# Windowed attention and gated delta layer with product-key expert lookup

A Trainium2 kernel in raw Bass, and a series of changes to it. Each change is traced through the code, then its result is given.

The kernel handles the sequence in blocks of 128 rows: block 0 is written out ahead of the loops, and later blocks run in `Fori` loops on each engine, apart from the last, which the tensor, scalar and vector engines have written out after theirs. SP loads weight chunks, most of them through the two buffers `chunk[0]` and `chunk[1]`, while the chunks in `KEPT` stay in SBUF; in block 0 the slots of `ring` serve as extra chunk buffers. The tensor, scalar and vector engines run `mix(n)` (attention, delta rule, output projection and expert selection), and at each `mark` in it they do some of the previous block's expert pairs, whose rows Pool gathers into `ring`. Explicit semaphores order everything: `chunk_used` counts consumed chunks, `gathered` and `added` guard the ring slots, and `rows_staged`, `sums_read` and `out_ready` hand whole blocks on. `Signal.at(n, k)` turns a block number and a count within the block into a threshold.

## The inputs

The reference program's inputs, by name, type and shape:

~~~text
x: float32 [1, 1024, 1024]
positions: int32 [1, 1024]
w_in: float32 [1024, 2824]
attn_sinks: float32 [8]
conv_w: float32 [4, 1536]
a_log: float32 [4]
dt_bias: float32 [4]
dn_norm_g: float32 [128]
w_out: float32 [1024, 1024]
ln1_g: float32 [1024]
ln1_b: float32 [1024]
peer_w_query: float32 [1024, 2048]
peer_sub_keys: float32 [8, 2, 128, 128]
peer_u: float32 [16384, 1024]
peer_v: float32 [16384, 1024]
ln2_g: float32 [1024]
ln2_b: float32 [1024]
~~~

## The kernel

This version passes the check below. Parts that the changes do not touch are left out, as marked.

~~~python
import math
from contextlib import ExitStack
import numpy as np
import concourse.bass as bass
from concourse import mybir
from concourse.alu_op_type import AluOpType as ALU
ACT = mybir.ActivationFunctionType
AX = mybir.AxisListType
F32, I32, U32 = mybir.dt.float32, mybir.dt.int32, mybir.dt.uint32
P = 128
SEQ, D = 1024, 1024
NB = SEQ // P
KT = D // P
HEADS, KV, HD = 8, 2, 64
GROUP = HEADS // KV
HALF = HD // 2
DH, DK = 4, 128
CHUNK = 64
TAPS = 4
PH, KEYS, TOPK = 8, 128, 16
LISTS = 2 * PH
SLOTS = PH * TOPK
ALPHA = 2.0 ** 0.25
LN_EPS, RMS_EPS, L2_EPS = 1e-5, 1e-6, 1e-6
NEG = -1e30
LOWEST = -3e38
W = 256
IN_CHUNKS = (HEADS * HD + 2 * KV * HD + 4 * DH * DK) // W
OUT_CHUNKS = D // W
Q_CHUNKS = LISTS * P // W
CHUNKS = IN_CHUNKS + OUT_CHUNKS + Q_CHUNKS
RING = 8
PAIRS = SLOTS // 2
SPAN = P // 2
STAGED = 112
DIAGS = 4
KEPT = (0, 1, IN_CHUNKS, IN_CHUNKS + 1)
STREAMED = [c for c in range(CHUNKS) if c not in KEPT]
EARLY = 2 + RING * 2 * D // (KT * W)
TWO_PI = (6.28125, 2029.0 / 2 ** 20, 2 * math.pi - 6.28125 - 2029.0 / 2 ** 20)
CONSTS = {}
_at = 0
for _name, _width in (("ident", P), ("one", 1), ("upto", P), ("strict", P), ("same16", P), ("off32", P),
                      ("off64", P), ("same64", P), ("band", 2 * P), ("iota", TOPK),
                      ("freq", HALF), ("eps_ln", 1), ("eps_rms", 1), ("eps_l2", 1), ("ln_qscale", 1),
                      ("halves", P // 2)):
    CONSTS[_name] = (_at, _at + _width)
    _at += _width
CONST_COLS = _at
def constants():
    i, j = np.arange(P)[:, None], np.arange(P)[None, :]
    same = lambda w: (i // w) == (j // w)
# ... lines 53 to 61 left out
        "band": np.where((c > i) & (c <= i + P), 0.0, NEG),
        "iota": row(np.arange(TOPK)),
        "freq": row(np.float32(10000.0) ** (-np.arange(HALF, dtype=np.float32) / np.float32(HALF))),
        "eps_ln": full(LN_EPS), "eps_rms": full(RMS_EPS), "eps_l2": full(L2_EPS),
        "ln_qscale": full(math.log(DK ** -0.5)),
        "halves": (i % SPAN) == np.arange(SPAN)[None, :],
    }
    return np.concatenate([np.asarray(parts[k], np.float32) for k in CONSTS], axis=1)
STEPS = dict(
    rope=1, gates=1, taps1=1, scores=2, taps2=1, softmax=1, turn_p=1, att_o=2,
    norms=2, decay=2, kk=1, aT=1, pow2=2, pow4=2, pow8=1, prod3=1, turn32=2, merge32=1, turn64=1,
    merge64=1, solve=2, ws0=1, kv0=2, ws1=1, kv1=1, dn=2, o_T=1, out0=2, out1=1, x1_T=1, qu0=1,
    top0=1, more0=1, sel0=1, rest0=1, pick0=1, top1=1, more1=1, sel1=1, rest1=1, pick1=1,
    top2=1, more2=1, sel2=1, rest2=1, pick2=1, top3=1, more3=1, sel3=1, rest3=1, pick3=1,
)
NEXT_IN = ("more1", "sel1", "rest1", "pick1", "top2", "more2", "sel2", "rest2", "pick2", "top3", "more3")
AFTER_IN = ("sel3", "rest3", "pick3")
assert 2 * sum(STEPS.values()) >= STAGED + RING
class Marks:
    def __init__(self, pairs=None, behind={}):
        self.names, self.pairs, self.behind, self.done = list(STEPS), pairs, behind, 0
    def __call__(self, name):
        assert self.names.pop(0) == name
        if self.pairs:
            self.pairs(self.done, self.done + STEPS[name])
            self.done += STEPS[name]
        if name in self.behind:
            self.behind[name]()
class Signal:
    def __init__(self, sem, per_block, before):
        self.sem, self.per_block, self.before = sem, per_block, before
    def at(self, n, k):
        assert k + self.before > 0
        return self.sem, n * self.per_block + (k + self.before)
def build(nc, io):
    ctx = ExitStack()
    with ctx:
        def sb(name, cols, dt=F32, parts=P):
            return ctx.enter_context(nc.sbuf_tensor(name, [parts, cols], dt))
        def sem(name):
            return ctx.enter_context(nc.semaphore(name))
        def signal(name, per_block=1, before=0):
            return Signal(sem(name), per_block, before)
        bank = [ctx.enter_context(nc.psum_tensor(f"bank{i}", [P, 512], F32)) for i in range(6)]
        expert_sum = [ctx.enter_context(nc.psum_tensor(f"expert_sum{i}", [P, 512], F32)) for i in range(2)]
        const = sb("const", CONST_COLS)
        C = {k: const[:, a:b] for k, (a, b) in CONSTS.items()}
# ... lines 109 to 121 left out
        LN_ROWS = slice(HD, HD + 8)
        v_rows = sb("v_rows", 2 * KV * HD)
        conv_in = sb("conv_in", 3 * DH * (P + TAPS - 1))
        chunk = [sb(f"chunk{i}", KT * W) for i in range(2)]
        ring = sb("ring", RING * 2 * D)
        kept = sb("kept", len(KEPT) * KT * W)
        conv = sb("conv", 3 * DH * P)
        z = sb("z", DH * DK)
# ... lines 130 to 134 left out
        gate_used = sb("gate_used", SLOTS)
        expert_used = sb("expert_used", SLOTS, U32)
        small = sb("small", 216)
        tiles = 18
# ... lines 139 to 142 left out
        def tile(i, k=1):
            return arena[:, i * 512:(i + k) * 512] if i < tiles else conv[:, (i - tiles) * 512:(i - tiles + k) * 512]
        def by_head(ap, h=DH):
            return ap.rearrange("p (h c) -> p h c", h=h)
        def col(i, k=1):
            return small[:, i:i + k]
        def over_cols(ap, k):
            return ap.unsqueeze(2).to_broadcast([P, ap.shape[1], k])
        def over_heads(ap, h):
            return ap.unsqueeze(1).to_broadcast([P, h, ap.shape[1]])
        S_BETA, S_EB, S_AX, S_NX, S_MN, S_SP, S_G, S_GC, S_GL, S_EGC, S_BG, S_KD = (4 * i for i in range(12))
        S_MAX, S_NMAX, S_SUM, S_SNK, S_DEN, S_RIN = (48 + 8 * i for i in range(6))
        S_SS, S_VE, S_LN, S_R, S_T = (96 + 4 * i for i in range(5))
        S_LN1, S_OUT = 120, 200
        S_GM, S_GS, S_GR = 160, 168, 176
        S_RT = 184
        setup_in = sem("setup_in")
        late_in = sem("late_in")
        first_staged = sem("first_staged")
        kept_in = [sem(f"kept_in{i}") for i in range(len(KEPT))]
        early_in = [sem(f"early_in{i}") for i in range(EARLY)]
        passed = sem("passed")
# ... lines 165 to 246 left out
        chosen = signal("chosen", 2, before=1)
        gathered = [signal(f"gathered{i}", 16 * len(range(i, SLOTS, RING))) for i in range(RING)]
        dotted = signal("dotted", SLOTS)
        gelued = signal("gelued", PAIRS)
        weighted = signal("weighted", SLOTS)
        rows_staged = signal("rows_staged", 1, before=1)
        diag_ready = signal("diag_ready", SLOTS)
        added = signal("added", SLOTS, before=RING)
        sums_read = signal("sums_read", 1, before=1)
        out_ready = signal("out_ready", 1, before=2)
        staged = signal("staged", 2)
        stored = signal("stored", 16, before=32)
        DVE_STEPS, ACT_STEPS, LN_STEPS = 91, 6, 7
# ... lines 260 to 268 left out
        vrows = v_rows[:, :].rearrange("p (s c) -> p s c", s=2)
        ring3 = ring[:, :].rearrange("p (r c) -> p r c", r=RING)
        A_ROT, A_T = 16, 10
        A_QT = 8
        A_P, A_PT = 0, 4
        A_ATT = 2
        att = arena[:, A_ATT * 512:(A_ATT + 2) * 512]
        A_SQ = 12
# ... lines 277 to 279 left out
        A_Z, A_TT, A_U, A_WT, A_VN = A_N2, A_N2T, A_N4, A_N4T, A_N8
        A_N, A_O = A_UG, A_DD
        A_QP, A_S, A_CAND, A_HOT, A_BEST = 0, 4, 8, 12, 14
        best = [arena[:, (A_BEST * 512 + i * LISTS * TOPK):(A_BEST * 512 + (i + 1) * LISTS * TOPK)] for i in range(3)]
        best_v, best_i, best_if = best[0], best[1].bitcast(U32), best[2]
        top = [arena[:, (A_BEST + 2) * 512 + i * SLOTS:(A_BEST + 2) * 512 + (i + 1) * SLOTS] for i in range(6)]
        top_v, top_p, pos_hi, pos_lo, pos_u, pos_v = top[0], top[1].bitcast(U32), top[2], top[3], top[4].bitcast(U32), top[5].bitcast(U32)
        rot = arena[:, A_ROT * 512:A_ROT * 512 + 640].rearrange("p (h c) -> p h c", c=HD)
        rtmp = [arena[:, A_T * 512 + 320 * i:A_T * 512 + 320 * (i + 1)].rearrange("p (h c) -> p h c", c=HALF)
# ... lines 289 to 292 left out
        def kept_chunk(c):
            i = KEPT.index(c)
            return kept[:, i * KT * W:(i + 1) * KT * W]
        def early_place(s):
            i = s % EARLY
            return chunk[i][:, :] if i < 2 else ring[:, (i - 2) * KT * W:(i - 1) * KT * W]
        def alone(eng):
            eng.sem_inc(passed, 1)
        @block.sync
        def _(sp):
# ... lines 303 to 307 left out
            for c in range(1, CHUNKS):
                if c == IN_CHUNKS:
                    sp.dma_start(x1[:, :], io["x"][0]).then_inc(x_loaded.sem, 16)
                if c in KEPT:
                    sp.dma_start(kept_chunk(c), io["weights"][c]).then_inc(kept_in[KEPT.index(c)], 16)
                    continue
                s = STREAMED.index(c)
                if s >= EARLY:
                    sp.wait_ge(*chunk_used.at(0, STREAMED[s - EARLY] + 1))
                sp.dma_start(early_place(s), io["weights"][c]).then_inc(early_in[s % EARLY], 16)
            for i in range(2):
                sp.sem_inc(chunk_in[i].sem, chunk_in[i].per_block)
            with sp.Fori(1, NB) as n:
                sp.wait_ge(*o_T.at(n - 1, 2))
                alone(sp)
                sp.dma_start(xT[:, :], io["xT"][bass.ds(n, 1), :, :].rearrange("n p c -> (n p) c")).then_inc(xT_in.sem, 16)
                for s, c in enumerate(STREAMED):
                    if c == IN_CHUNKS + 2:
                        sp.wait_ge(*rows_staged.at(n, 0))
                        alone(sp)
                        sp.dma_start(x1[:, :], io["x"][bass.ds(n, 1), :, :].rearrange("n p c -> (n p) c")).then_inc(x_loaded.sem, 16)
                    sp.wait_ge(*chunk_used.at(n, STREAMED[s - 2] + 1 if s > 1 else 0))
                    alone(sp)
                    sp.dma_start(chunk[s % 2][:, :], io["weights"][c]).then_inc(chunk_in[s % 2].sem, 16)
            sp.wait_ge(*stored.at(NB, 0))
        def ring_free(j):
            before = j - RING if j >= RING else (SLOTS - 1 - (SLOTS - 1 - j) % RING) - SLOTS
            return before + 1
        def arrived(j):
            return 16 * (j // RING + 1)
        @block.gpsimd
        def _(pool):
            def gathers(n, first=0):
                for j in range(first, SLOTS):
                    if j in (first, STAGED):
                        pool.wait_ge(*staged.at(n, 1 + (j == STAGED)))
                        alone(pool)
                    pool.wait_ge(*added.at(n, ring_free(j)))
                    gather(j)
            def gather(j):
                alone(pool)
                pool.indirect_dma_start(
                    out=ring[:, (j % RING) * 2 * D:(j % RING + 1) * 2 * D], out_offset=None, in_=io["uv"],
                    in_offset=bass.IndirectOffsetOnAxis(ap=expert_used[:, j:j + 1], axis=0),
                ).then_inc(gathered[j % RING].sem, 16)
            pool.wait_ge(first_staged, 1)
            for j in range(RING):
                pool.wait_ge(*chunk_used.at(0, 1 + max(c for s, c in enumerate(STREAMED) if s % EARLY == 2 + j)))
                gather(j)
            gathers(0, RING)
            with pool.Fori(1, NB) as n:
                gathers(n)
        @block.tensor
        def _(pe):
# ... lines 362 to 367 left out
            def use_chunk(n, c, early):
                if c in KEPT:
                    if early:
                        pe.wait_ge(kept_in[KEPT.index(c)], 16)
                    return kept_chunk(c).rearrange("p (k c) -> p k c", k=KT)
                s = STREAMED.index(c)
                if early:
                    pe.wait_ge(early_in[s % EARLY], 16 * (s // EARLY + 1))
                    return early_place(s).rearrange("p (k c) -> p k c", k=KT)
                pe.wait_ge(*chunk_in[s % 2].at(n, 16 * (s // 2 + 1)))
                return ch[s % 2]
            def tokens_out(n, c, out, act, early):
                w = use_chunk(n, c, early)
                for k in range(KT):
                    mm = pe.matmul(out, act[:, k, :], w[:, k, :], start=(k == 0), stop=(k == KT - 1))
                mm.then_inc(chunk_used.sem, 1)
            def channels_out(n, c, outs, act, early):
                w = use_chunk(n, c, early)
                for i, out in enumerate(outs):
                    for k in range(KT):
                        mm = pe.matmul(out, w[:, k, i * P:(i + 1) * P], act[:, k, :], start=(k == 0), stop=(k == KT - 1))
                mm.then_inc(chunk_used.sem, 1)
            def each_head(out, lhsT, rhs):
                for h in range(DH):
                    hs = slice(h * P, (h + 1) * P)
                    mm = pe.matmul(out[:, hs], lhsT[:, hs], rhs[:, hs], start=True, stop=True)
                return mm
            def turn_each(out, in_, k=4, parts=P):
                for h in range(k):
                    mm = pe.transpose(out[:, h * P:(h + 1) * P], in_[:, h * P:(h + 1) * P], ident)
                return mm
            pe.sem_inc(chunk_used.sem, 1)
            pe.sem_inc(added.sem, RING)
            def ln_row(banks, row, done):
                for i in range(2):
                    k = HD + 2 * row + i
                    mm = pe.matmul(banks[i][:, :], ident[LN_ROWS, k:k + 1].to_broadcast([8, P]), k_keys[LN_ROWS, :], start=True, stop=True)
                mm.then_inc(done.sem, 1)
            def in_chunk(n, c, early=False):
                if c == 0:
                    pe.wait_ge(*xT_in.at(n, 16))
                    tokens_out(n, 0, bank[5][:, 0:W], xTv, early)
                if c == 1:
                    tokens_out(n, 1, bank[5][:, W:2 * W], xTv, early)
                if c == 2:
                    if early:
                        pe.wait_ge(setup_in, setup)
                    for k in range(KT):
                        pe.matmul(bank[3][:, W:W + 2 * DH], xTv[:, k, :], ba[:, k, :], start=(k == 0), stop=(k == KT - 1))
                    tokens_out(n, 2, bank[3][:, 0:W], xTv, early)
                if 3 <= c < 9:
                    t, i = (c - 3) // 2, (c - 3) % 2
                    if c == 5:
                        pe.wait_ge(*att_copied.at(n, 1))
                    if c == 7:
                        pe.wait_ge(*att_copied.at(n, 2))
                    channels_out(n, c, [bank[(4, 5, 3)[t]][:, (2 * i + j) * P:(2 * i + j + 1) * P] for j in range(2)], xTv, early)
                if c >= 9:
                    pe.wait_ge(*conv_copied.at(n, 1))
                    tokens_out(n, c, bank[4][:, (c - 9) * W:(c - 8) * W], xTv, early)
            def mix(n, mark, early=False, onward=True):
                pe.wait_ge(*roped.at(n, 2))
                alone(pe)
                for h in range(HEADS):
                    mm = pe.transpose(bank[h // 4][0:HD, (h % 4) * P:(h % 4 + 1) * P], rot[:, h, :], ident)
                mm.then_inc(att_T.sem, 1)
                pe.wait_ge(*out_ready.at(n, -1))
                alone(pe)
                for g in range(KV):
                    mm = pe.transpose(bank[2][0:HD, g * P:(g + 1) * P], rot[:, HEADS + g, :], ident)
                mm.then_inc(att_T.sem, 1)
                mark("rope")
                mark("gates")
                mark("taps1")
                pe.wait_ge(*att_Tc.at(n, 3))
                pe.wait_ge(*z_copied.at(n, 1))
                pe.wait_ge(*conv_copied.at(n, 3))
                for h in range(HEADS):
                    mm = pe.matmul(bank[2 + h // 2][:, (h % 2) * 2 * P:(h % 2 + 1) * 2 * P],
                                   arena[0:HD, A_QT * 512 + h * P:A_QT * 512 + (h + 1) * P], keysT[:, h // GROUP, :],
                                   start=True, stop=True)
                    if h % 2:
                        mm.then_inc(scored.sem, 1)
# ... lines 451 to 515 left out
                mark("prod3")
                for m, (e, b) in enumerate(((A_E32, (5, 0, 1)), (A_E64, (3, 4, 5)))):
                    if m == 0:
                        pe.wait_ge(*prod_added.at(n, 3))
                    else:
                        pe.wait_ge(*merged.at(n, 1))
                    each_head(bank[b[0]], tile(e), tile(A_R)).then_inc(turn.sem, 1)
# ... lines 523 to 534 left out
                for c in range(2):
                    rows = slice(c * CHUNK, (c + 1) * CHUNK)
                    if c == 0:
                        pe.wait_ge(*state_new.at(n, 0))
                    else:
                        pe.wait_ge(*state_new.at(n, 1))
                        pe.wait_ge(*o_copied.at(n, 1))
# ... lines 542 to 565 left out
                for c in range(OUT_CHUNKS):
                    tokens_out(n, IN_CHUNKS + c, bank[3 + c // 2][:, (c % 2) * W:(c % 2 + 1) * W], oTv, early)
                    if c % 2:
                        mark(f"out{c // 2}")
# ... lines 570 to 573 left out
                pe.wait_ge(*x1_Tc.at(n, 2))
                def query_chunks(i):
                    if i >= 2:
                        pe.wait_ge(*queries_c.at(n, i - 1))
                    for c in (2 * i, 2 * i + 1):
                        b = bank[i % 2]
                        channels_out(n, IN_CHUNKS + OUT_CHUNKS + c, [b[:, (2 * (c % 2) + j) * P:(2 * (c % 2) + j + 1) * P] for j in range(2)], oTv, early)
                def score_keys(i):
                    pe.wait_ge(*queries_c.at(n, i + 1))
                    if i:
                        pe.wait_ge(*key_scores_c.at(n, i))
                    for j in range(4):
                        l = 4 * i + j
                        mm = pe.matmul(bank[2][:, j * P:(j + 1) * P], arena[:, (A_QP + i % 2) * 512 + j * P:(A_QP + i % 2) * 512 + (j + 1) * P],
                                       sk[:, l, :], start=True, stop=True)
                    mm.then_inc(key_scores.sem, 1)
                query_chunks(0)
                score_keys(0)
                mark("qu0")
                query_chunks(1)
                mark("top0")
                score_keys(1)
                mark("more0")
                query_chunks(2)
                mark("sel0")
                score_keys(2)
                mark("rest0")
                query_chunks(3)
                mark("pick0")
                score_keys(3)
                mark("top1")
                for c, name in enumerate(NEXT_IN):
                    if onward:
                        in_chunk(n + 1, c)
                    mark(name)
                for name in AFTER_IN:
                    mark(name)
            def experts(n, last):
                for q in range(taken[0], last):
                    if q == 0:
                        pe.wait_ge(*sums_read.at(n, 0))
                    for j in (2 * q, 2 * q + 1):
                        pe.wait_ge(*gathered[j % RING].at(n, arrived(j)))
                    pe.wait_ge(*diag_ready.at(n, 2 * q + 2))
                    for i in range(2):
                        for c in range(2):
                            j = 2 * q + c
                            mm = pe.matmul(expert_sum[i][c * SPAN:(c + 1) * SPAN, :],
                                           diag[:, (j % DIAGS) * SPAN:(j % DIAGS + 1) * SPAN],
                                           ring3[:, j % RING, D + i * 512:D + (i + 1) * 512],
                                           start=(q == 0), stop=(q == PAIRS - 1), tile_position=(0, c * SPAN))
                            if i == 1:
                                mm.then_inc(added.sem, 1)
                taken[0] = last
            def second_norm_rows(n, onward):
                pe.wait_ge(*key_scores_c.at(n, 4))
                if onward:
                    pe.wait_ge(*conv_copied.at(n + 1, 3))
                    pe.wait_ge(*z_copied.at(n + 1, 1))
                ln_row(LN2_G, 2, ln2_rows)
                ln_row(LN2_B, 3, ln2_rows)
            taken = [0]
            for c in range(IN_CHUNKS):
                in_chunk(0, c, early=True)
            mix(0, Marks(), early=True)
            with pe.Fori(1, NB - 1) as n:
# ... lines 640 to 643 left out
            taken[0] = 0
            mix(NB - 1, Marks(lambda a, b: experts(NB - 2, b - 1)), onward=False)
            second_norm_rows(NB - 1, False)
            experts(NB - 2, PAIRS)
            taken[0] = 0
            experts(NB - 1, RING)
            pe.wait_ge(*out_ready.at(NB - 2, 1))
            second_norm_rows(NB - 1, False)
            experts(NB - 1, PAIRS)
        @block.scalar
        def _(act):
            steps = [0]
            def then(n, ins):
                steps[0] += 1
                ins.then_inc(act_done.sem, 1)
                act.wait_ge(*act_done.at(n, steps[0]))
# ... lines 660 to 669 left out
            def conv_part(n, t):
                act.wait_ge(*chunk_used.at(n, 5 + 2 * t))
                if t == 0:
                    act.wait_ge(*conv_tail.at(n, 0))
                act.copy(conv3[:, DH * t:DH * (t + 1), TAPS - 1:TAPS - 1 + P], by_head(bank[(4, 5, 3)[t]][:, :])).then_inc(conv_copied.sem, 1)
            def first_taps(n, tiles):
                for t in tiles:
                    act.wait_ge(*conv_copied.at(n, t // DH + 1))
                    act.activation(convo[:, t, :], conv3[:, t, 0:P], ACT.Copy, scale=conv_w[:, t * TAPS:t * TAPS + 1]).then_inc(tap0.sem, 1)
            def in_out(n, c):
                if c == 1:
                    act.wait_ge(*chunk_used.at(n, 2))
                    act.copy(att[:, 0:512], bank[5][:, :]).then_inc(att_copied.sem, 1)
                if c == 2:
                    act.wait_ge(*chunk_used.at(n, 3))
                    act.copy(att[:, 512:776], bank[3][:, 0:264]).then_inc(att_copied.sem, 1)
                if c in (4, 6, 8):
                    conv_part(n, c // 2 - 2)
                    first_taps(n, range(DH * (c // 2 - 2), DH * (c // 2 - 1)))
                if c == 10:
                    act.wait_ge(*chunk_used.at(n, IN_CHUNKS))
                    act.copy(z[:, :], bank[4][:, :]).then_inc(z_copied.sem, 1)
            def mix(n, mark, onward=True):
# ... lines 693 to 745 left out
                mark("aT")
                for k, (dst, b) in enumerate(((A_N2, 1), (A_N2T, 3), (A_N4, 4), (A_N4T, 5), (A_N8, 1))):
                    act.wait_ge(*sq.at(n, k + 1))
                    act.copy(tile(dst), bank[b][:, :]).then_inc(sq_copied.sem, 1)
                    if k in (1, 3, 4):
                        mark({1: "pow2", 3: "pow4", 4: "pow8"}[k])
                mark("prod3")
                for k, (dst, b) in enumerate(((A_Z, 5), (A_TT, 0), (A_Z, 3), (A_TT, 4))):
                    act.wait_ge(*turn.at(n, k + 1))
                    act.copy(tile(dst), bank[b][:, :]).then_inc(turn_copied.sem, 1)
                    if k % 2:
                        mark(("turn32", "turn64")[k // 2])
                        mark(("merge32", "merge64")[k // 2])
                for k, (dst, b) in enumerate(((A_U, 0), (A_WT, 1))):
                    act.wait_ge(*solved.at(n, k + 1))
                    act.copy(tile(dst), bank[b][:, :]).then_inc(solved_copied.sem, 1)
# ... lines 762 to 776 left out
                mark("out0")
                act.wait_ge(*var_ready.at(n, 1))
                then(n, act.activation(col(S_LN1), col(S_LN1 + 3), ACT.Ln, bias=C["eps_ln"]))
                act.activation(col(S_LN1), col(S_LN1), ACT.Exp, scale=-0.5).then_inc(root.sem, 1)
                mark("out1")
                for i in range(2):
                    act.wait_ge(*x1_T.at(n, i + 1))
                    act.copy(oT[:, i * 512:(i + 1) * 512], bank[3 + i][:, :]).then_inc(x1_Tc.sem, 1)
                mark("x1_T")
                def queries_out(i):
                    act.wait_ge(*chunk_used.at(n, IN_CHUNKS + OUT_CHUNKS + 2 * (i + 1)))
                    act.copy(tile(A_QP + i % 2), bank[i % 2][:, :]).then_inc(queries_c.sem, 1)
                def key_scores_out(i):
                    act.wait_ge(*key_scores.at(n, i + 1))
                    act.copy(tile(A_S + i), bank[2][:, :]).then_inc(key_scores_c.sem, 1)
                queries_out(0)
                key_scores_out(0)
                mark("qu0")
                queries_out(1)
                mark("top0")
                key_scores_out(1)
                mark("more0")
                queries_out(2)
                mark("sel0")
                key_scores_out(2)
                mark("rest0")
                queries_out(3)
                mark("pick0")
                key_scores_out(3)
                mark("top1")
                for c, name in enumerate(NEXT_IN):
                    if onward:
                        in_out(n + 1, c)
                    mark(name)
                for name in AFTER_IN[:-1]:
                    mark(name)
                act.wait_ge(*best_sub.at(n, 1))
                act.activation(gate[:, :], gate[:, :], ACT.Exp).then_inc(best_exp.sem, 1)
                mark("pick3")
            def experts(n, first, last):
                if first == 0:
                    act.wait_ge(*rows_staged.at(n, 1))
                for q in range(first, last):
                    pair = (2 * q, 2 * q + 1)
                    act.wait_ge(*dotted.at(n, 2 * q + 2))
                    act.activation(h_raw[:, pair[0]:pair[1] + 1], h_raw[:, pair[0]:pair[1] + 1], ACT.Gelu).then_inc(gelued.sem, 1)
                    act.wait_ge(*gelued.at(n, q + 1))
                    for j in pair:
                        act.activation(h_raw[:, j:j + 1], h_raw[:, j:j + 1], ACT.Copy, scale=gate_used[:, j:j + 1]).then_inc(weighted.sem, 1)
                    for j in pair:
                        act.wait_ge(*weighted.at(n, j + 1))
                        act.wait_ge(*added.at(n, j - DIAGS + 1))
                        act.activation(diag[:, (j % DIAGS) * SPAN:(j % DIAGS + 1) * SPAN], C["halves"], ACT.Copy,
                                       scale=h_raw[:, j:j + 1]).then_inc(diag_ready.sem, 1)
            def finish(n):
                act.wait_ge(*var_out.at(n, 1))
                act.activation(col(S_OUT), col(S_OUT + 3), ACT.Ln, bias=C["eps_ln"]).then_inc(act_out_done.sem, 1)
                act.wait_ge(*act_out_done.at(n, 1))
                act.activation(col(S_OUT), col(S_OUT), ACT.Exp, scale=-0.5).then_inc(root_out.sem, 1)
                act.wait_ge(*out_ready.at(n, 1))
                act.dma_start(io["out"][bass.ds(n, 1), :, :].rearrange("n p c -> (n p) c"), o_cat[:, :]).then_inc(stored.sem, 16)
            def late_loads():
                act.dma_start(sub_keys[:, :], io["sub_keys"]).then_inc(late_in, 16)
                act.dma_start(k_keys[LN_ROWS, :], io["ln_rows"]).then_inc(late_in, 16)
            for c in range(IN_CHUNKS):
                in_out(0, c)
            mix(0, Marks(behind={"gates": late_loads}))
            with act.Fori(1, NB - 1) as n:
# ... lines 845 to 848 left out
            marks = Marks(lambda a, b: experts(NB - 2, a, b))
            mix(NB - 1, marks, onward=False)
            experts(NB - 2, marks.done, PAIRS)
            finish(NB - 2)
# ... lines 853 to 856 left out
        def _(dve):
            steps = [0]
            setup_step = setup_steps
            def then(n, ins):
                steps[0] += 1
                ins.then_inc(dve_done.sem, 1)
                dve.wait_ge(*dve_done.at(n, steps[0]))
            count = [0]
            def first(ins):
                count[0] += 1
                ins.then_inc(setup_step, 1)
                dve.wait_ge(setup_step, count[0])
# ... lines 869 to 889 left out
            def wrap(t):
                for op, edge, shift in ((ALU.is_gt, math.pi, -2 * math.pi), (ALU.is_lt, -math.pi, 2 * math.pi)):
                    first(ts(over, t[:, :], edge, shift, op, ALU.mult))
                    first(tt(t[:, :], t[:, :], over, ALU.add))
# ... lines 894 to 901 left out
            def refine(then, y, v, eps, t):
                then(tt(t, y, y, ALU.mult))
                then(stt(out=t, in0=v, scalar=eps, in1=t, op0=ALU.add, op1=ALU.mult))
                then(ts(t, t, -0.5, 1.5, ALU.mult, ALU.add))
                then(tt(y, y, t, ALU.mult))
# ... lines 907 to 933 left out
                def maxima(part):
                    for one in lists:
                        ins = dve.max(values[:, one[part]], one[2])
                    then(n, ins)
                    alone(dve)
# ... lines 939 to 951 left out
            def conv_taps(n, k):
                for t in range(3 * DH):
                    if k == 1:
                        dve.wait_ge(*tap0.at(n, t + 1))
                    else:
                        dve.wait_ge(*conv_step.at(n, (k - 2) * 3 * DH + t + 1))
                    stt(out=convo[:, t, :], in0=conv3[:, t, k:k + P], scalar=conv_w[:, t * TAPS + k:t * TAPS + k + 1],
                        in1=convo[:, t, :], op0=ALU.mult, op1=ALU.add).then_inc(conv_step.sem, 1)
            def mix(n, mark):
# ... lines 961 to 1057 left out
                for k, b, name in ((1, 3, "pow8"), (2, 4, "prod3")):
# ... lines 1059 to 1061 left out
                    mark(name)
                for m, b in enumerate((1, 5)):
                    mark(("turn32", "turn64")[m])
                    dve.wait_ge(*merge.at(n, m + 1))
# ... lines 1066 to 1097 left out
                for i in range(2):
                    dve.wait_ge(*chunk_used.at(n, IN_CHUNKS + 2 * (i + 1)))
                    ins = stt(out=x1[:, i * 512:(i + 1) * 512], in0=x1[:, i * 512:(i + 1) * 512], scalar=ALPHA,
                              in1=bank[3 + i][:, :], op0=ALU.mult, op1=ALU.add)
# ... lines 1102 to 1109 left out
                for i in range(4):
                    dve.wait_ge(*key_scores_c.at(n, i + 1))
                    then(n, sixteen_best(n, best_v, best_i, [arena[:, A_S * 512 + l * KEYS:A_S * 512 + (l + 1) * KEYS] for l in range(4 * i, 4 * i + 4)], 4 * i,
                                         lambda: mark(f"top{i}")))
                    keys_of = slice(4 * i * TOPK, 4 * (i + 1) * TOPK)
                    dve.tensor_copy(best_if[:, keys_of], best_i[:, keys_of])
# ... lines 1116 to 1128 left out
                    then(n, ts(pos_v[:, two], top_p[:, two], TOPK - 1, None, ALU.bitwise_and))
                    dve.tensor_copy(pos_hi[:, two], pos_u[:, two])
                    then(n, dve.tensor_copy(pos_lo[:, two], pos_v[:, two]))
                    sides = [(side, h) for side in range(2) for h in pair]
                    for side, h in sides:
                        ph = (pos_hi, pos_lo)[side][:, h * TOPK:(h + 1) * TOPK]
                        ins = tt(hot[:, 2 * side + h % 2], over_heads(C["iota"], TOPK), over_cols(ph, TOPK), ALU.is_equal)
                    then(n, ins)
                    for side, h in sides:
                        ins = tt(hot[:, 2 * side + h % 2], hot[:, 2 * side + h % 2], bi[:, h, side, :].unsqueeze(1).to_broadcast([P, TOPK, TOPK]), ALU.mult)
                    then(n, ins)
                    for side, pos_s in enumerate((pos_hi, pos_lo)):
                        ins = dve.tensor_reduce(pos_s[:, two], hot[:, 2 * side:2 * side + 2].rearrange("p h k i -> p (h k) i"), AX.X, ALU.add)
                    then(n, ins)
                    ins = stt(out=pos_hi[:, two], in0=pos_hi[:, two], scalar=float(KEYS), in1=pos_lo[:, two], op0=ALU.mult, op1=ALU.add)
                    if i < 3:
                        then(n, ins)
                        mark(f"pick{i}")
                ins.then_inc(chosen.sem, 1)
                dve.wait_ge(*best_exp.at(n, 1))
                then(n, dve.tensor_reduce(col(S_GS, PH), gt, AX.X, ALU.add))
                then(n, dve.reciprocal(col(S_GR, PH), col(S_GS, PH)))
                tt(gt, gt, over_cols(col(S_GR, PH), TOPK), ALU.mult).then_inc(chosen.sem, 1)
                mark("pick3")
            def by_pair(dst, src, first, last):
                to = dst[:, first:last].rearrange("p (m c) -> p m c", c=2)
                of = src[:, first:last].rearrange("p (m s) -> p m s", s=2)
                for s in range(2):
                    for c in range(2):
                        ins = dve.tensor_copy(to[s * SPAN:(s + 1) * SPAN, :, c], of[c * SPAN:(c + 1) * SPAN, :, s])
                return ins
            def stage_first_ring():
                by_pair(expert_used, pos_hi, 0, RING).then_inc(first_staged, 1)
            def stage_experts(n, part, start=0):
                s = (start, STAGED) if part == 0 else (STAGED, SLOTS)
                dve.wait_ge(*chosen.at(n, 1))
                by_pair(expert_used, pos_hi, *s).then_inc(staged.sem, 1)
            def stage_rows(n):
                dve.wait_ge(*chosen.at(n, 2))
                by_pair(gate_used, gate, 0, SLOTS)
                for s in range(2):
                    for c in range(2):
                        ins = dve.tensor_copy(x_pair[s * SPAN:(s + 1) * SPAN, c * D:(c + 1) * D], x1[c * SPAN:(c + 1) * SPAN, :])
                ins.then_inc(rows_staged.sem, 1)
            def experts(n, first, last):
                if first == 0:
                    dve.wait_ge(*rows_staged.at(n, 1))
                for q in range(first, last):
                    for j in (2 * q, 2 * q + 1):
                        dve.wait_ge(*gathered[j % RING].at(n, arrived(j)))
                        u = ring3[:, j % RING, 0:D]
                        dve.tensor_tensor_reduce(u, u, x_pair[:, (j % 2) * D:(j % 2 + 1) * D], 1.0, 0.0, ALU.mult, ALU.add, h_raw[:, j:j + 1]).then_inc(dotted.sem, 1)
            def finish(n, onward):
                done = [0]
                def then_out(ins):
                    done[0] += 1
                    ins.then_inc(dve_out_done.sem, 1)
                    dve.wait_ge(*dve_out_done.at(n, done[0]))
                dve.wait_ge(*added.at(n, SLOTS))
                x_out = x_pair[:, 0:D]
                for i in range(2):
                    for c in range(2):
                        rows = slice(c * SPAN, (c + 1) * SPAN)
                        ins = stt(out=x_out[rows, i * 512:(i + 1) * 512], in0=x_pair[rows, c * D + i * 512:c * D + (i + 1) * 512],
                                  scalar=ALPHA, in1=expert_sum[i][rows, :], op0=ALU.mult, op1=ALU.add)
                ins.then_inc(sums_read.sem, 1)
                dve.wait_ge(*sums_read.at(n, 1))
                dve.wait_ge(*stored.at(n, 0))
                if onward:
                    dve.wait_ge(*chunk_used.at(n + 2, IN_CHUNKS))
                layer_norm(then_out, x_out, LN2_G, LN2_B, ln2_rows.at(n, 1), ln2_rows.at(n, 2), o_cat, S_OUT, var_out, root_out.at(n, 1)).then_inc(out_ready.sem, 1)
                dve.wait_ge(*out_ready.at(n, 1))
                assert done[0] == LN_STEPS, done
            mix(0, Marks(behind={"pick0": stage_first_ring}))
            assert steps[0] == DVE_STEPS, steps
            stage_experts(0, 0, RING)
            stage_experts(0, 1)
            stage_rows(0)
            with dve.Fori(1, NB - 1) as n:
                marks = Marks(lambda a, b: experts(n - 1, a, b))
                mix(n, marks)
                stage_experts(n, 0)
                experts(n - 1, marks.done, PAIRS)
                stage_experts(n, 1)
                finish(n - 1, True)
                stage_rows(n)
            marks = Marks(lambda a, b: experts(NB - 2, a, b))
            mix(NB - 1, marks)
            stage_experts(NB - 1, 0)
            experts(NB - 2, marks.done, PAIRS)
            stage_experts(NB - 1, 1)
            finish(NB - 2, False)
            stage_rows(NB - 1)
            experts(NB - 1, 0, PAIRS)
            finish(NB - 1, False)
def chunked(w):
    d, m = w.shape
    return np.ascontiguousarray(w.reshape(d // P, P, m // W, W).transpose(2, 1, 0, 3)).reshape(m // W, P, -1)
def by_partition(a):
    return np.ascontiguousarray(a.reshape(-1, P, a.shape[1]).transpose(1, 0, 2)).reshape(P, -1)
def kernel(**inputs):
# ... lines 1230 to 1253 left out
    io = {k: nc.dram_tensor(f"in_{k}", v.shape, mybir.dt.from_np(v.dtype), kind="ExternalInput").ap() for k, v in arrays.items()}
    io["out"] = nc.dram_tensor("out_0", (NB, P, D), F32, kind="ExternalOutput").ap()
# ... lines 1256 to 1259 left out
~~~

## The check

Each version is built for the chip and then run in the instruction-level simulator with its race detector on. The run must end, and the outputs must be finite and agree with the reference within bounds. A version can fail by a data race (a PSUM bank conflict among them), a semaphore race, a deadlock, NaN or inf, wrong values, a read of memory that it has not written, or a refusal by the build. The simulator fills memory that was never written with NaN and refuses most reads of bytes that still belong to an earlier tile.

## Change 1, to the kernel above

~~~diff
--- before.py
+++ after.py
@@ -322,7 +322,7 @@
                 alone(sp)
                 sp.dma_start(xT[:, :], io["xT"][bass.ds(n, 1), :, :].rearrange("n p c -> (n p) c")).then_inc(xT_in.sem, 16)
                 for s, c in enumerate(STREAMED):
-                    if c == IN_CHUNKS + 2:
+                    if c == IN_CHUNKS + 3:
                         sp.wait_ge(*rows_staged.at(n, 0))
                         alone(sp)
                         sp.dma_start(x1[:, :], io["x"][bass.ds(n, 1), :, :].rearrange("n p c -> (n p) c")).then_inc(x_loaded.sem, 16)
~~~

The SP engine's per-block load of `x1` moves from just before the load of chunk `IN_CHUNKS + 2` to just before that of chunk `IN_CHUNKS + 3`. Two things are to be checked: whether `x1` is overwritten only after `stage_rows` of the previous block and filled before the residual add reads it, and whether the waits on `rows_staged`, `chunk_used` and `x_loaded` form no cycle in the new order.

`stage_rows` copies `x1` into `x_pair` with four instructions, and the last carries `ins.then_inc(rows_staged.sem, 1)`. SP's wait `rows_staged.at(n, 0)` asks for n + 1, which with `before=1` means the stagings of blocks 0 to n - 1. The moved `if` keeps that wait directly ahead of the DMA into `x1`. `STREAMED` is [2..10, 13..22], so chunk 14 occurs once per block, at position 10, and `x_loaded` gains its 16 in every block for the residual add. `x1` is neither overwritten early nor left unfilled.

On DVE, from block 2 on, `stage_rows(n - 1)` follows `finish(n - 2, True)`, which waits for `chunk_used.at(n, 11)`; for block 1, `stage_rows(0)` follows `mix(0)`, in which PE takes no chunk of block 1 past 10. Chunks 0 and 1 are kept, and chunks 2 to 10 are positions 0 to 8, all issued by SP ahead of position 10. Chunk 13, at position 9, now goes out ahead of the `rows_staged` wait and needs only chunk 9 used; chunk 14 needs chunk 10 used. SP's wait on `rows_staged` depends on no load that SP has yet to issue, so the waits form no cycle.

Verdict: it passes the check.

Result: the version passed the check.

## Change 2, on top of change 1

~~~diff
--- before.py
+++ after.py
@@ -29,7 +29,8 @@
 OUT_CHUNKS = D // W
 Q_CHUNKS = LISTS * P // W
 CHUNKS = IN_CHUNKS + OUT_CHUNKS + Q_CHUNKS
-RING = 8
+RING = 7
+FIRST = RING + 1
 PAIRS = SLOTS // 2
 SPAN = P // 2
 STAGED = 112
@@ -1158,7 +1159,7 @@
                         ins = dve.tensor_copy(to[s * SPAN:(s + 1) * SPAN, :, c], of[c * SPAN:(c + 1) * SPAN, :, s])
                 return ins
             def stage_first_ring():
-                by_pair(expert_used, pos_hi, 0, RING).then_inc(first_staged, 1)
+                by_pair(expert_used, pos_hi, 0, FIRST).then_inc(first_staged, 1)
             def stage_experts(n, part, start=0):
                 s = (start, STAGED) if part == 0 else (STAGED, SLOTS)
                 dve.wait_ge(*chosen.at(n, 1))
@@ -1201,7 +1202,7 @@
                 assert done[0] == LN_STEPS, done
             mix(0, Marks(behind={"pick0": stage_first_ring}))
             assert steps[0] == DVE_STEPS, steps
-            stage_experts(0, 0, RING)
+            stage_experts(0, 0, FIRST)
             stage_experts(0, 1)
             stage_rows(0)
             with dve.Fori(1, NB - 1) as n:
~~~

`RING` drops from 8 to 7, and a new constant `FIRST`, equal to 8, sets how many columns of `expert_used` are staged first. Two things are to be checked: whether `ring_free`, `arrived` and the counts of `added` and `gathered` protect every slot when `RING` divides neither a pair nor `SLOTS`, and whether each column of `expert_used` is written before its `gather` reads it.

For j of 7 or more `ring_free(j)` is j - 6, so gather j waits until slot user j - 7 is added. For j from 0 to 6 it picks the last index of the previous block with the same remainder, between 121 and 127. The smallest k is -6, and `before=RING` lifts it to 1, matching `pe.sem_inc(added.sem, RING)`. `gathered[i]` counts 19 gathers a block for i of 0 and 1 and 18 otherwise, and `arrived(j)` asks for 16 * (j // 7 + 1). PE's `added` follows `diag_ready`, hence the pair's `dotted`, so DVE has also left the slot. Gather 2q + 1 needs slot user 2q - 6, of pair q - 3, which, inside `mix`, PE has added at an earlier mark, as it stays one pair behind and a mark holds at most two pairs. Every slot is protected without a cycle.

`by_pair(expert_used, pos_hi, 0, FIRST)` writes columns 0 to 7 as four whole pairs, and Pool waits on `first_staged` before gathers 0 to 6. `gathers(0, RING)` starts at j = 7 with `staged.at(0, 1)`, raised after columns 8 to 111 are written; column 7 was staged earlier. Columns from 112 wait for the second `staged`. Each column precedes its gather. `EARLY` falls to 9, and the waits of SP, PE and Pool on the early buffers are all computed from it.

Verdict: it passes the check.

Result: the version passed the check.

## Change 3, on top of change 2

~~~diff
--- before.py
+++ after.py
@@ -35,7 +35,7 @@
 SPAN = P // 2
 STAGED = 112
 DIAGS = 4
-KEPT = (0, 1, IN_CHUNKS, IN_CHUNKS + 1)
+KEPT = (0, 1, IN_CHUNKS, IN_CHUNKS + 1, IN_CHUNKS + 2)
 STREAMED = [c for c in range(CHUNKS) if c not in KEPT]
 EARLY = 2 + RING * 2 * D // (KT * W)
 TWO_PI = (6.28125, 2029.0 / 2 ** 20, 2 * math.pi - 6.28125 - 2029.0 / 2 ** 20)
~~~

Chunk `IN_CHUNKS + 2` joins `KEPT`, so it is loaded once, stays in `kept` and leaves `STREAMED`. Two things are to be checked: whether the loop over `STREAMED` still reaches the chunk that triggers the load of `x1` in every block, and whether `early_in`, `chunk_in` and `chunk_used` counts match the buffers that the renumbered `STREAMED` positions select.

`KEPT` is (0, 1, 11, 12, 13), so `STREAMED` is [2..10, 14..22], 18 entries. SP's test `if c == IN_CHUNKS + 3:` asks for 14, which stands once in that list, at position 9. The `rows_staged` wait there depends, through `finish`, on `chunk_used.at(n, 11)`, and chunks 2 to 10 are positions 0 to 8, already issued. `x1` is loaded in every block.

`EARLY` is 9, so each early buffer takes positions s and s + 9. SP waits for the first to be used, and PE waits for 16 and then 32 on `early_in`. Chunk 13 lands in the fifth part of `kept` under `kept_in[4]`; `kept` takes 2048 more columns, the width of the ring slot that `RING = 7` gave up.

From block 1 position s uses `chunk[s % 2]` and, from s = 2, waits for `STREAMED[s - 2]`, its last occupant; chunk 16 waits for chunk 14. Nine loads raise each `chunk_in` by 144 a block, and PE's last wait in a block is 16 * (16 // 2 + 1) = 144. `tokens_out` still counts chunk 13, so `chunk_used` gains 23.

Verdict: it passes the check.

Result: the version passed the check.

## Change 4, to the kernel above

This one passes the check and is taken as given; some later changes start from it.

~~~diff
--- before.py
+++ after.py
@@ -789,6 +789,10 @@
                 def key_scores_out(i):
                     act.wait_ge(*key_scores.at(n, i + 1))
                     act.copy(tile(A_S + i), bank[2][:, :]).then_inc(key_scores_c.sem, 1)
+                def next_out(*chunks):
+                    if onward:
+                        for c in chunks:
+                            in_out(n + 1, c)
                 queries_out(0)
                 key_scores_out(0)
                 mark("qu0")
~~~

## Change 5, on top of change 4

~~~diff
--- before.py
+++ after.py
@@ -74,8 +74,6 @@
     top0=1, more0=1, sel0=1, rest0=1, pick0=1, top1=1, more1=1, sel1=1, rest1=1, pick1=1,
     top2=1, more2=1, sel2=1, rest2=1, pick2=1, top3=1, more3=1, sel3=1, rest3=1, pick3=1,
 )
-NEXT_IN = ("more1", "sel1", "rest1", "pick1", "top2", "more2", "sel2", "rest2", "pick2", "top3", "more3")
-AFTER_IN = ("sel3", "rest3", "pick3")
 assert 2 * sum(STEPS.values()) >= STAGED + RING
 class Marks:
     def __init__(self, pairs=None, behind={}):
@@ -587,27 +585,28 @@
                         mm = pe.matmul(bank[2][:, j * P:(j + 1) * P], arena[:, (A_QP + i % 2) * 512 + j * P:(A_QP + i % 2) * 512 + (j + 1) * P],
                                        sk[:, l, :], start=True, stop=True)
                     mm.then_inc(key_scores.sem, 1)
+                def next_in(*chunks):
+                    if onward:
+                        for c in chunks:
+                            in_chunk(n + 1, c)
                 query_chunks(0)
                 score_keys(0)
                 mark("qu0")
-                query_chunks(1)
-                mark("top0")
-                score_keys(1)
-                mark("more0")
-                query_chunks(2)
-                mark("sel0")
-                score_keys(2)
-                mark("rest0")
-                query_chunks(3)
-                mark("pick0")
-                score_keys(3)
-                mark("top1")
-                for c, name in enumerate(NEXT_IN):
-                    if onward:
-                        in_chunk(n + 1, c)
-                    mark(name)
-                for name in AFTER_IN:
-                    mark(name)
+                for i in range(4):
+                    if i < 3:
+                        query_chunks(i + 1)
+                        mark(f"top{i}")
+                        score_keys(i + 1)
+                        mark(f"more{i}")
+                        for k, name in enumerate(("sel", "rest", "pick")):
+                            next_in(3 * i + k)
+                            mark(f"{name}{i}")
+                    else:
+                        for k, name in enumerate(("top", "more")):
+                            next_in(9 + k)
+                            mark(f"{name}{i}")
+                        for name in ("sel", "rest", "pick"):
+                            mark(f"{name}{i}")
             def experts(n, last):
                 for q in range(taken[0], last):
                     if q == 0:
@@ -796,24 +795,21 @@
                 queries_out(0)
                 key_scores_out(0)
                 mark("qu0")
-                queries_out(1)
-                mark("top0")
-                key_scores_out(1)
-                mark("more0")
-                queries_out(2)
-                mark("sel0")
-                key_scores_out(2)
-                mark("rest0")
-                queries_out(3)
-                mark("pick0")
-                key_scores_out(3)
-                mark("top1")
-                for c, name in enumerate(NEXT_IN):
-                    if onward:
-                        in_out(n + 1, c)
-                    mark(name)
-                for name in AFTER_IN[:-1]:
-                    mark(name)
+                for i in range(4):
+                    if i < 3:
+                        queries_out(i + 1)
+                        mark(f"top{i}")
+                        key_scores_out(i + 1)
+                        mark(f"more{i}")
+                        for k, name in enumerate(("sel", "rest", "pick")):
+                            next_out(3 * i + k)
+                            mark(f"{name}{i}")
+                    else:
+                        for k, name in enumerate(("top", "more")):
+                            next_out(9 + k)
+                            mark(f"{name}{i}")
+                        mark("sel3")
+                        mark("rest3")
                 act.wait_ge(*best_sub.at(n, 1))
                 act.activation(gate[:, :], gate[:, :], ACT.Exp).then_inc(best_exp.sem, 1)
                 mark("pick3")
~~~

The tensor and scalar engines now interleave the next block's input chunks with the current block's query chunks and key scores, in place of running them afterwards. Two things are to be checked: whether SP loads chunks in the order in which the tensor engine's `chunk_in` waits need them, and whether each `chunk_used` count still identifies the chunk whose consumption its waiters assume.

In `mix(0)` PE now runs query chunks 15 to 18 and then `next_in(0)`, `next_in(1)` and `next_in(2)`. Chunks 0 and 1 are kept, but chunk 2 is position 0 of `STREAMED`, so `use_chunk` waits on `chunk_in[0].at(1, 16)`. SP issues that load only past `chunk_used.at(n, 0)` at n = 1: one initial count plus the 23 chunks of block 0, which is 24. PE has raised `chunk_used` to 1 + 19 + 2 = 22, and chunks 19 to 22 stand behind its wait. PE waits for SP's load and SP for PE's chunks, so neither moves. The scalar engine stops in `in_out(1, 1)`, which asks for `chunk_used.at(1, 2)`, 26.

The counts are also misread. Pool's wait before `gather(3)` is `chunk_used.at(0, 20)`, 21, meant for chunk 19 in ring slot 3. The count 22 lets it pass while chunk 19 is unread, and the gather may overwrite those weights. PE has halted at chunk 2, ahead of `query_chunks(2)`, so they are never read, and the deadlock is what the kernel meets first.

Verdict: it deadlocks.

Result: the version deadlocked.

~~~text
DeadlockException: Deadlock detected!
simulate(): machine quiescent with 41 timeline(s) still parked — deadlock:
  core 0 I-114: parked on SemWait { wait: SyncWait { sync_type: semaphore, id: 126, ant_name: Some("chunk_used"), wait_mode: sem_ge_reg, wait_value: None, wait_reg: Some("SP_tmp_111") }, receive_overhead_ns: 0 }
  core 0 I-2326: parked on DeviceAcquire { device: Engine { engine: PE, component: WAIT_STAGE }, role: OTHER, parts: DeviceParts { mask: 65535, mode: 0 } }
  core 0 I-2326: parked on SemWait { wait: SyncWait { sync_type: semaphore, id: 124, ant_name: Some("chunk_in0"), wait_mode: sem_ge_imm, wait_value: Some(176), wait_reg: None }, receive_overhead_ns: 29 }
  core 0 I-2327: parked on DeviceAcquire { device: Engine { engine: PE, component: WAIT_STAGE }, role: OTHER, parts: DeviceParts { mask: 65535, mode: 0 } }
[cut]
~~~

## Change 6, on top of change 4

This one passes the check and is taken as given; a later change starts from it.

~~~diff
--- before.py
+++ after.py
@@ -587,6 +587,10 @@
                         mm = pe.matmul(bank[2][:, j * P:(j + 1) * P], arena[:, (A_QP + i % 2) * 512 + j * P:(A_QP + i % 2) * 512 + (j + 1) * P],
                                        sk[:, l, :], start=True, stop=True)
                     mm.then_inc(key_scores.sem, 1)
+                def next_in(*chunks):
+                    if onward:
+                        for c in chunks:
+                            in_chunk(n + 1, c)
                 query_chunks(0)
                 score_keys(0)
                 mark("qu0")
@@ -789,10 +793,6 @@
                 def key_scores_out(i):
                     act.wait_ge(*key_scores.at(n, i + 1))
                     act.copy(tile(A_S + i), bank[2][:, :]).then_inc(key_scores_c.sem, 1)
-                def next_out(*chunks):
-                    if onward:
-                        for c in chunks:
-                            in_out(n + 1, c)
                 queries_out(0)
                 key_scores_out(0)
                 mark("qu0")
~~~

## Change 7, on top of change 6

~~~diff
--- before.py
+++ after.py
@@ -74,8 +74,6 @@
     top0=1, more0=1, sel0=1, rest0=1, pick0=1, top1=1, more1=1, sel1=1, rest1=1, pick1=1,
     top2=1, more2=1, sel2=1, rest2=1, pick2=1, top3=1, more3=1, sel3=1, rest3=1, pick3=1,
 )
-NEXT_IN = ("more1", "sel1", "rest1", "pick1", "top2", "more2", "sel2", "rest2", "pick2", "top3", "more3")
-AFTER_IN = ("sel3", "rest3", "pick3")
 assert 2 * sum(STEPS.values()) >= STAGED + RING
 class Marks:
     def __init__(self, pairs=None, behind={}):
@@ -432,7 +430,6 @@
                     mm = pe.transpose(bank[h // 4][0:HD, (h % 4) * P:(h % 4 + 1) * P], rot[:, h, :], ident)
                 mm.then_inc(att_T.sem, 1)
                 pe.wait_ge(*out_ready.at(n, -1))
-                alone(pe)
                 for g in range(KV):
                     mm = pe.transpose(bank[2][0:HD, g * P:(g + 1) * P], rot[:, HEADS + g, :], ident)
                 mm.then_inc(att_T.sem, 1)
@@ -594,24 +591,21 @@
                 query_chunks(0)
                 score_keys(0)
                 mark("qu0")
-                query_chunks(1)
-                mark("top0")
-                score_keys(1)
-                mark("more0")
-                query_chunks(2)
-                mark("sel0")
-                score_keys(2)
-                mark("rest0")
-                query_chunks(3)
-                mark("pick0")
-                score_keys(3)
-                mark("top1")
-                for c, name in enumerate(NEXT_IN):
-                    if onward:
-                        in_chunk(n + 1, c)
-                    mark(name)
-                for name in AFTER_IN:
-                    mark(name)
+                for i in range(4):
+                    if i < 3:
+                        query_chunks(i + 1)
+                        mark(f"top{i}")
+                        score_keys(i + 1)
+                        mark(f"more{i}")
+                        for k, name in enumerate(("sel", "rest", "pick")):
+                            next_in(3 * i + k)
+                            mark(f"{name}{i}")
+                    else:
+                        for k, name in enumerate(("top", "more")):
+                            next_in(9 + k)
+                            mark(f"{name}{i}")
+                        for name in ("sel", "rest", "pick"):
+                            mark(f"{name}{i}")
             def experts(n, last):
                 for q in range(taken[0], last):
                     if q == 0:
@@ -793,27 +787,28 @@
                 def key_scores_out(i):
                     act.wait_ge(*key_scores.at(n, i + 1))
                     act.copy(tile(A_S + i), bank[2][:, :]).then_inc(key_scores_c.sem, 1)
+                def next_out(*chunks):
+                    if onward:
+                        for c in chunks:
+                            in_out(n + 1, c)
                 queries_out(0)
                 key_scores_out(0)
                 mark("qu0")
-                queries_out(1)
-                mark("top0")
-                key_scores_out(1)
-                mark("more0")
-                queries_out(2)
-                mark("sel0")
-                key_scores_out(2)
-                mark("rest0")
-                queries_out(3)
-                mark("pick0")
-                key_scores_out(3)
-                mark("top1")
-                for c, name in enumerate(NEXT_IN):
-                    if onward:
-                        in_out(n + 1, c)
-                    mark(name)
-                for name in AFTER_IN[:-1]:
-                    mark(name)
+                for i in range(4):
+                    if i < 3:
+                        queries_out(i + 1)
+                        mark(f"top{i}")
+                        key_scores_out(i + 1)
+                        mark(f"more{i}")
+                        for k, name in enumerate(("sel", "rest", "pick")):
+                            next_out(3 * i + k)
+                            mark(f"{name}{i}")
+                    else:
+                        for k, name in enumerate(("top", "more")):
+                            next_out(9 + k)
+                            mark(f"{name}{i}")
+                        mark("sel3")
+                        mark("rest3")
                 act.wait_ge(*best_sub.at(n, 1))
                 act.activation(gate[:, :], gate[:, :], ACT.Exp).then_inc(best_exp.sem, 1)
                 mark("pick3")
~~~

The next block's input chunks are interleaved with the current block's query and key-score steps on the tensor and scalar engines, and `alone(pe)` after the `out_ready` wait is dropped. Two things are to be checked: whether every `chunk_used` count still stands for the chunks its waiters assume consumed, and whether SP can issue each streamed chunk before the tensor engine waits on `chunk_in` for it.

Each `tokens_out` and `channels_out` adds 1 to `chunk_used`, and waiters take the sum as a position in chunk order. PE uses chunks 0 to 18 and then, through `next_in` in `mix(0)`, chunks 0 and 1 of block 1, so the count is 1 + 19 + 2 = 22. `queries_out(2)` waits on `chunk_used.at(0, 21)`, also 22, which is meant to say that chunks 19 and 20 are in `bank[0]`; they are not. Pool's wait before `gather(4)` has the same threshold and guards chunk 20 in the ring. The counts no longer name their chunks.

That fault does not reach a result, because PE then runs `next_in(2)`. Chunk 2 is streamed, so PE waits on `chunk_in[0].at(1, 16)`. SP sends it only after `chunk_used.at(1, 0)`: the initial 1 and all 23 chunks of block 0, 24. The count stands at 22, and chunks 19 to 22 come later in PE's program. The scalar engine is held in `in_out(1, 1)` at 26, ahead of `queries_out(2)`. PE waits for SP and SP for PE, so the kernel deadlocks.

Verdict: it deadlocks.

Result: the version deadlocked.

~~~text
DeadlockException: Deadlock detected!
simulate(): machine quiescent with 41 timeline(s) still parked — deadlock:
  core 0 I-114: parked on SemWait { wait: SyncWait { sync_type: semaphore, id: 126, ant_name: Some("chunk_used"), wait_mode: sem_ge_reg, wait_value: None, wait_reg: Some("SP_tmp_111") }, receive_overhead_ns: 0 }
  core 0 I-2325: parked on DeviceAcquire { device: Engine { engine: PE, component: WAIT_STAGE }, role: OTHER, parts: DeviceParts { mask: 65535, mode: 0 } }
  core 0 I-2325: parked on SemWait { wait: SyncWait { sync_type: semaphore, id: 124, ant_name: Some("chunk_in0"), wait_mode: sem_ge_imm, wait_value: Some(176), wait_reg: None }, receive_overhead_ns: 29 }
  core 0 I-2326: parked on DeviceAcquire { device: Engine { engine: PE, component: WAIT_STAGE }, role: OTHER, parts: DeviceParts { mask: 65535, mode: 0 } }
[cut]
~~~

## Change 8, on top of change 2

~~~diff
--- before.py
+++ after.py
@@ -35,7 +35,7 @@
 SPAN = P // 2
 STAGED = 112
 DIAGS = 4
-KEPT = (0, 1, IN_CHUNKS, IN_CHUNKS + 1)
+KEPT = (0, 1, IN_CHUNKS, IN_CHUNKS + 1, IN_CHUNKS + 2)
 STREAMED = [c for c in range(CHUNKS) if c not in KEPT]
 EARLY = 2 + RING * 2 * D // (KT * W)
 TWO_PI = (6.28125, 2029.0 / 2 ** 20, 2 * math.pi - 6.28125 - 2029.0 / 2 ** 20)
@@ -323,7 +323,7 @@
                 alone(sp)
                 sp.dma_start(xT[:, :], io["xT"][bass.ds(n, 1), :, :].rearrange("n p c -> (n p) c")).then_inc(xT_in.sem, 16)
                 for s, c in enumerate(STREAMED):
-                    if c == IN_CHUNKS + 3:
+                    if c == IN_CHUNKS + 2:
                         sp.wait_ge(*rows_staged.at(n, 0))
                         alone(sp)
                         sp.dma_start(x1[:, :], io["x"][bass.ds(n, 1), :, :].rearrange("n p c -> (n p) c")).then_inc(x_loaded.sem, 16)
~~~

Chunk `IN_CHUNKS + 2` joins `KEPT`, and the trigger for SP's per-block load of `x1` goes back from chunk `IN_CHUNKS + 3` to chunk `IN_CHUNKS + 2`. Two things are to be checked: whether `chunk_in` and `early_in` counts agree with the positions in the new `STREAMED`, and whether the loop over `STREAMED` meets the trigger once per block, so that `x_loaded` advances.

`STREAMED` becomes [2..10, 14..22]. `EARLY` is 9, so in block 0 each early buffer takes positions s and s + 9, and PE waits for 16 and then 32 on `early_in`. From block 1 each chunk buffer gets nine loads, 144 on its `chunk_in`, and PE's waits rise from 16 to 144. Chunk 13 comes from `kept`. These counts agree.

SP's loop loads `x1` under `if c == IN_CHUNKS + 2:`, with c taken from `STREAMED`. The value is 13, absent from the list, so the test is false at all 18 positions. Only block 0, whose loop runs over `range(1, CHUNKS)`, raises `x_loaded`, by 16. DVE's wait ahead of block 1's residual add needs another 16 and never ends.

DVE then issues no further `dotted` for block 0's pairs. The scalar engine's `experts` waits on `dotted`, PE's on `diag_ready`, and Pool's next gather on `added`. PE, held after chunk 12, has not used chunk 14, so SP stops before chunk 16 at `chunk_used.at(1, 15)`. Nothing left in SP's program loads `x1`, and every engine is parked.

Verdict: it deadlocks.

Result: the version deadlocked.

~~~text
DeadlockException: Deadlock detected!
simulate(): machine quiescent with 41 timeline(s) still parked — deadlock:
  core 0 I-11418: parked on SemWait { wait: SyncWait { sync_type: semaphore, id: 123, ant_name: Some("x_loaded"), wait_mode: sem_ge_reg, wait_value: None, wait_reg: Some("DVE_tmp_9262") }, receive_overhead_ns: 11 }
  core 0 I-167: parked on SemWait { wait: SyncWait { sync_type: semaphore, id: 126, ant_name: Some("chunk_used"), wait_mode: sem_ge_reg, wait_value: None, wait_reg: Some("SP_tmp_164") }, receive_overhead_ns: 0 }
  core 0 I-3234: parked on DeviceAcquire { device: Engine { engine: PE, component: WAIT_STAGE }, role: OTHER, parts: DeviceParts { mask: 65535, mode: 0 } }
[cut]
~~~
